# A change to a kernel

A Trainium2 kernel in raw Bass. Each change is traced through the code before it is run; then its result is given, and at the end why.

## The inputs

From the reference program:

~~~python
D_MODEL = 1024
BATCH = 1
SEQ = 256
DEPTH = 4
CTX_LEN = 256
GRID_W = 64
N_MIXERS = 3
EPS = 1e-6
NA_HEADS = 16
NA_HEAD_DIM = D_MODEL // NA_HEADS
NA_KH = 8
NA_KW = 16
NA_SCALE = NA_HEAD_DIM ** -0.5
RET_HEADS = 4
RET_QK_DIM = D_MODEL // RET_HEADS
RET_V_DIM = 2 * D_MODEL // RET_HEADS
RET_CHUNK = 128
ROPE_BASE = 10000.0
CONV_WIDTH = 31
FFN_HIDDEN = 2816
FFN_CONV_WIDTH = 3
N_NA_LAYERS = (DEPTH + 2) // 3
N_RET_LAYERS = (DEPTH + 1) // 3
N_CONV_LAYERS = DEPTH // 3
kernel_name = 'hybrid_na_retnet_conformer_dit'
F32 = jnp.float32
_drawn_inputs = setup_inputs
def setup_inputs(seed: int = 0) -> dict:
    key = jax.random.key(seed)
    ks = iter(jax.random.split(key, 48))
    D = D_MODEL
    def nrm(shape, scale):
        return jax.random.normal(next(ks), shape, F32) * scale
    base_logit = jnp.log(jnp.power(2.0, 5.0 + jnp.arange(RET_HEADS, dtype=F32)) - 1.0)
    return {
        'x': nrm((BATCH, SEQ, D), 1.0),
        'c': nrm((BATCH, D), 1.0),
        'ctx': nrm((BATCH, CTX_LEN, D), 1.0),
        'c_ctx': nrm((D,), 1.0),
        'ada_w': nrm((DEPTH, D, 6 * D), D ** -0.5),
        'ada_b': nrm((DEPTH, 6 * D), 0.02),
        'norm_mix': 1.0 + nrm((DEPTH, D), 0.1),
        'norm_ffn': 1.0 + nrm((DEPTH, D), 0.1),
        'na_w_qkv': nrm((N_NA_LAYERS, D, 3 * D), D ** -0.5),
        'na_w_o': nrm((N_NA_LAYERS, D, D), D ** -0.5),
        'na_q_gain': 1.0 + nrm((N_NA_LAYERS, NA_HEAD_DIM), 0.1),
        'na_k_gain': 1.0 + nrm((N_NA_LAYERS, NA_HEAD_DIM), 0.1),
        'na_rpb': nrm((N_NA_LAYERS, NA_HEADS, 2 * NA_KH - 1, 2 * NA_KW - 1), 0.1),
        'ret_w_q': nrm((N_RET_LAYERS, D, RET_HEADS * RET_QK_DIM), D ** -0.5),
        'ret_w_k': nrm((N_RET_LAYERS, D, RET_HEADS * RET_QK_DIM), D ** -0.5),
        'ret_w_v': nrm((N_RET_LAYERS, D, RET_HEADS * RET_V_DIM), D ** -0.5),
        'ret_w_g': nrm((N_RET_LAYERS, D, RET_HEADS * RET_V_DIM), D ** -0.5),
        'ret_w_o': nrm((N_RET_LAYERS, RET_HEADS * RET_V_DIM, D), (RET_HEADS * RET_V_DIM) ** -0.5),
        'ret_gn_gain': 1.0 + nrm((N_RET_LAYERS, RET_HEADS * RET_V_DIM), 0.1),
        'ret_decay_logit': base_logit + nrm((N_RET_LAYERS, 2, RET_HEADS), 0.1),
        'cv_w_pw1': nrm((N_CONV_LAYERS, D, 2 * D), D ** -0.5),
        'cv_b_pw1': nrm((N_CONV_LAYERS, 2 * D), 0.02),
        'cv_w_dw': nrm((N_CONV_LAYERS, CONV_WIDTH, D), CONV_WIDTH ** -0.5),
        'cv_b_dw': nrm((N_CONV_LAYERS, D), 0.02),
        'cv_ln_g': 1.0 + nrm((N_CONV_LAYERS, D), 0.1),
        'cv_ln_b': nrm((N_CONV_LAYERS, D), 0.02),
        'cv_w_pw2': nrm((N_CONV_LAYERS, D, D), D ** -0.5),
        'cv_b_pw2': nrm((N_CONV_LAYERS, D), 0.02),
        'ffn_w_up': nrm((DEPTH, D, 2 * FFN_HIDDEN), D ** -0.5),
        'ffn_w_dw': nrm((DEPTH, FFN_CONV_WIDTH, FFN_HIDDEN), FFN_CONV_WIDTH ** -0.5),
        'ffn_b_dw': nrm((DEPTH, FFN_HIDDEN), 0.02),
        'ffn_w_down': nrm((DEPTH, FFN_HIDDEN, D), FFN_HIDDEN ** -0.5),
    }
def setup_inputs(seed=0):
    import zlib
    import numpy as np
    out = dict(_drawn_inputs(seed))
    spreads = {}
    factors = {'na_q_gain': 4.091,
     'na_k_gain': 4.361,
     'na_rpb': 8.0,
     'cv_b_pw1': 8.0,
     'cv_b_dw': 8.0,
     'cv_ln_b': 8.0,
     'cv_b_pw2': 6.909,
     'ffn_b_dw': 3.375}
    for name, (base, spread) in spreads.items():
        noise = np.random.default_rng([zlib.crc32(name.encode()), seed]).standard_normal(out[name].shape)
        drawn = base * np.exp(spread * noise) if base else spread * noise
        out[name] = __import__('jax').numpy.asarray(drawn.astype(out[name].dtype))
    for name, factor in factors.items():
        out[name] = (out[name] * factor).astype(out[name].dtype)
    return out
~~~

## The kernel

This version passes the check below. Parts that the changes do not touch are left out, as marked.

~~~python
from contextlib import ExitStack
import numpy as np
import concourse.bass as bass
from concourse import mybir
F32 = mybir.dt.float32
F32R = mybir.dt.float32r
ALU = mybir.AluOpType
ACT = mybir.ActivationFunctionType
AX = mybir.AxisListType.X
P = 128
D = 1024
C = D // P
CTX = 256
SEQ = 256
T = CTX + SEQ
# ... lines 16 to 20 left out
CT = slice(0, CTX)
XT = slice(CTX, T)
NA_HEADS = 16
# ... lines 24 to 49 left out
MODS = 6 * D // P
FIRST_SLICES = 4
ADA_FIRST = FIRST_SLICES
# ... lines 53 to 62 stand in the diff
HALVED = (0, 2, 1, 1, 1, 2, 1, 0)
V_BANKS = (6, 7, 0, 1), (2, 3, 4, 5)
QKV_BANKS = (0, 1, 2, 3), (4, 5, 6, 7)
FAR = 1e30
class Step:
    def __init__(self, first, per=0, i=0):
        self.first, self.per, self.i = first, per, i
# ... lines 70 to 72 left out
    def ahead(self, k):
        return Step(self.first + k, self.per, self.i)
# ... lines 75 to 77 left out
    for layer in range(DEPTH):
# ... lines 79 to 143 left out
def build(nc, x, ada, weights, ada_in, ada_bias, gain, na_gain, rpb, na_mask, rope, decay, dist, gn_gain,
# ... lines 145 to 147 left out
    with ctx:
# ... lines 149 to 162 left out
        total = sb("total", [P, T])
        square = sb("square", [P, 2, T])
# ... lines 165 to 170 stand in the diff
        bias_ada = sb("bias_ada", [P, DEPTH, 6 * C])
# ... lines 172 to 182 left out
        one = sb("one", [P, P])
# ... lines 184 to 186 left out
        eps = sb("eps", [P, 1])
# ... lines 188 to 247 left out
        cond_ready = sem("cond_ready")
# ... lines 249 to 271 left out
        last_squared = sem("last_squared")
# ... lines 273 to 276 left out
        norm_summed = sem("norm_summed")
        ctx_made = sem("ctx_made")
        ctx_added = sem("ctx_added")
        norm_root = sem("norm_root")
        token_rstd = sem("token_rstd")
        norm_diagonal = sem("norm_diagonal")
        norm_rstd = sem("norm_rstd")
        scale_ready = sem("scale_ready")
        norm_scaled = sem("norm_scaled")
        h_hi = sem("h_hi")
        h_ready = sem("h_ready")
# ... lines 288 to 379 left out
        def upto(r, tok):
            return 2 * r + 1 if tok == CT or r == 2 * DEPTH - 1 else 2 * r + 2
# ... lines 382 to 388 left out
        def spread_bank(r, tok):
            return bank[7 if HALVED[r] and tok == XT else 5]
        def streams(tok):
            return 2 if tok == ALL else 1
        def shared(n):
            return ALONE <= n < IN_SLICES or any(p["hosts"] and p["cond_up"] <= n < p["cond_down"] for p in layers)
        def shared_before(n):
            return sum(shared(q) for q in range(n))
        def weighed(n):
            return 2 * (n + 1) - shared_before(n + 1)
# ... lines 399 to 404 stand in the diff
            return sum(len(qkv_blocks(q, n)) for q in range(0, layer, 3) for n in range(4)) \
                + sum(len(qkv_blocks(layer, n)) for n in range(y))
        def halves(tok):
            return ((1, XT),) if tok == XT else ((0, CT), (1, XT))
        FIRST_CONSTS = [(identity, ident), (ones, one)]
# ... lines 410 to 425 left out
        def _(sp):
# ... lines 427 to 458 left out
            for layer, p in enumerate(layers):
                done = 0
                if layer % 3 == 2:
                    refill_and_shift(p)
                    done = 2 * C
# ... lines 464 to 472 left out
        def _(pool):
# ... lines 474 to 481 left out
            def scale_weights(n, per=0, i=0):
                pool.wait_ge(cond_weighed, weighed(n) + per * i)
                w = cond_w[:, n % COND_SLOTS, :]
                g.tensor_tensor(w, w, cond[:, 0, :], ALU.mult).then_inc(cond_scaled, 1)
# ... lines 486 to 496 left out
            def pairs_staged(layer):
# ... lines 498 to 500 left out
                else:
                    pool.wait_ge(norm_summed, 2)
                    pool.wait_ge(ada_rows_made, 4)
                some = NA_HEADS // 2
                for half in range(2):
                    if half:
                        pool.wait_ge(rel_ready, 2 * j + 1)
                    for par in range(2):
                        for a in range(6):
                            at = (j * NA_HEADS + some * half) * RPB_H * RPB_W + (a + 5 - par) * RPB_W - 48
# ... lines 511 to 531 stand in the diff
                    if b < 2:
                        pool.wait_ge(inverted, h.u0 // 2 + n // 2 + 1)
                        g.tensor_scalar(prob[n % 6][:, CT], prob[n % 6][:, CT], rinv[:, n // 2 % 4, par:par + 1], None,
                                        ALU.mult).then_inc(narrow_scaled, 1)
                pool.wait_ge(p_turned, h.u0 + h.n)
            g.memset(csilu[:, :, :], 0.0).then_inc(c_ready, 1)
            g.memset(eps[:, :], EPS).then_inc(c_ready, 1)
# ... lines 539 to 544 left out
            for layer, p in enumerate(layers):
# ... lines 546 to 567 left out
                else:
                    pool.wait_ge(norm_summed, upto(r, XT))
                    g.dma_start(quad_in[:, :], quad).then_inc(quad_loaded, 16)
                    g.memset(U[:, :, :, 0:CONV_PAD], 0.0).then_inc(pads_cleared, 1)
                    g.memset(U[:, :, :, CTX + CONV_PAD:], 0.0).then_inc(pads_cleared, 1)
                    pool.wait_ge(pads_cleared, 2)
# ... lines 574 to 579 stand in the diff
                                        quad_one.unsqueeze(1).to_broadcast([P, 4 * QUADS[c], QUAD]),
                                        quad_in[:, diagonals].unsqueeze(2).to_broadcast([P, 4 * QUADS[c], QUAD]), ALU.mult)\
# ... lines 582 to 607 left out
        def _(pe):
            t = nc.tensor
            def idle_products(count, b=7):
                for n in range(count):
                    t.transpose(bank[b][:, 0:P], ident[:, :], ident[:, :])
# ... lines 613 to 620 left out
            def tile(index, static, groups, hi, lo, tok, ready=None):
                pe.wait_ge(tile_free, index + 1)
                dst, k, count = bank[static % 4], 0, sum(n for _, n in groups)
# ... lines 624 to 632 left out
            def two_tiles(index, steps, tok, ready):
                pe.wait_ge(tile_free, index + len(steps))
                pe.wait_ge(lo_split, steps[-1].n + 1)
                for k in range(C):
                    pe.wait_ge(h_ready, ready + k + 1)
# ... lines 638 to 642 left out
            def three_tiles(index, steps, ready, r):
# ... lines 644 to 649 left out
                pe.wait_ge(lo_split, steps[1].n + 1)
                for k in range(C):
                    pe.wait_ge(h_ready, ready + k + 1)
# ... lines 653 to 662 stand in the diff
                for k in range(C):
                    pe.wait_ge(h_ready, ready + C + k + 1)
                    for m in range(2):
                        last = three(bank[m][:, XT], steps[m], slice(P * k, P * k + P), Hhi[:, k, XT],
# ... lines 667 to 670 left out
            def last_halves(index, tiles, groups, hi, lo, r):
# ... lines 672 to 681 left out
                done = 0
                for m in tiles:
# ... lines 684 to 692 stand in the diff
                            k, done = k + 1, done + 1
                        last.then_inc(weights_used, 1)
            def ada_product(dst, k, moving):
                j = k % 4
# ... lines 697 to 702 stand in the diff
                             start=b == blocks[0], stop=False)
                pe.wait_ge(last_squared, upto(r, tok))
                for b in blocks:
                    last = t.matmul(bank[4][:, 2 * b:2 * b + 2], last_square[:, P * b:P * b + P], one[:, 0:2],
                                    start=False, stop=b == blocks[-1])
                last.then_inc(norm_summed, streams(tok))
            def first_norm_sum():
                for n, (done, c) in enumerate(((first_added, 3), (first_added_too, 7))):
                    pe.wait_ge(done, 3)
# ... lines 712 to 714 left out
                last.then_inc(norm_summed, 2)
            def first_slice(nth):
                if nth:
                    pe.wait_ge(rows_copied, nth)
                for k in range(C):
                    if k % 2 == 0:
                        pe.wait_ge(first_ada[4 * nth + k // 2], 16)
                    last = ada_product(bank[6], k, ada_raw[:, 4 * nth + k // 2, 512 * (k % 2):512 * (k % 2) + 512])
                last.then_inc(ada_rows_made, 1)
            def first_cols(nth):
# ... lines 725 to 727 left out
                for q in range(4):
# ... lines 729 to 735 stand in the diff
                for i, peeled_off in peeled(pe, count // 2):
                    for y in range(2):
                        for b in range(TB):
                            if not peeled_off:
                                pe.wait_ge(tile_free, tile0 + b + 1 + TB * (y - 1) + 2 * TB * i)
                            elif V_BANKS[y][b] < 4:
# ... lines 742 to 752 left out
            def na(layer, p):
# ... lines 754 to 794 left out
                def by_streams():
                    pe.wait_ge(tile_free, tile0 + 2)
                    for k in range(C):
                        if k % 2 == 0:
                            pe.wait_ge(lo_split, p["mix"] + k // 2 + 1)
                        pe.wait_ge(h_ready, p["mix_ready"] + k + 1)
# ... lines 801 to 808 stand in the diff
                        last = chunk_products(0, k, (2, 3))
# ... lines 810 to 829 left out
                def scores(n):
                    i, par, b = h.units[n]
                    keys = CT if b < 2 else ALL
                    half = slice(64 * par, 64 * par + 64)
# ... lines 834 to 891 left out
            def retention(p):
# ... lines 893 to 899 left out
                def scores(h):
                    for kb in range(TB):
# ... lines 902 to 905 left out
                        dst = bank[kb][:, :] if kb < 2 else bank[2][:, CTX * (kb - 2):CTX * (kb - 1)]
# ... lines 907 to 953 left out
            def conv(p):
                def gated(c):
                    steps = [Step(p["mix"] + 2 * c + m) for m in range(2)]
# ... lines 957 to 1005 left out
                t.matmul(bank[3][:, :], one[:, :], ln_rest, start=True, stop=True).then_inc(ln_rest_spread, 1)
                pe.wait_ge(ln_diagonal, 1)
                t.matmul(bank[4][:, :], one[:, :], diagonal[:, :], start=True, stop=True).then_inc(ln_spread, 1)
# ... lines 1009 to 1016 left out
            def ffn(layer, p):
                last_layer = layer == DEPTH - 1
                tok = XT if last_layer else ALL
# ... lines 1020 to 1028 stand in the diff
                        two_tiles(p["up_tile"], steps[:2], tok, p["ffn_ready"])
                    elif first:
                        three_tiles(p["up_tile"], steps[:3], p["ffn_ready"], r)
                    for m in range(4):
                        if not (first and m < (2 if last_layer else 3)):
                            tile(p["up_tile"] + m + 4 * i, m, [(steps[m], C)], Hhi, Hlo, tok)
# ... lines 1035 to 1042 left out
            for r in range(2):
                for k in range(C):
                    last = t.matmul(bank[2 * r + k // 4][:, P * (k % 4):P * (k % 4 + 1)],
                                    csilu[:, k, r:r + 1].to_broadcast([P, P]), ident[:, :], start=True, stop=True)
# ... lines 1047 to 1056 stand in the diff
                if layer % 3 == 0:
                    na(layer, p)
                elif layer % 3 == 1:
# ... lines 1060 to 1064 left out
        def _(act):
# ... lines 1066 to 1069 left out
            def split(st):
                st = st.ahead(LEAD)
                if not isinstance(st.n, int) or st.n < n_groups:
                    split_group(st)
# ... lines 1074 to 1076 left out
            def sum_products(n, per=0, i=0):
                nth = shared_before(n)
                act.wait_ge(cond_scaled, nth + 1 + per * i)
                w = cond_w[:, n % COND_SLOTS, :]
                a.activation(w, w, ACT.Copy, accum_out=cond_sum[:, n % COND_SLOTS, 0:1]).then_inc(cond_summed, 1)
            def reload(n, end, per=0, i=0):
                if n + COND_SLOTS < end:
                    if shared(n):
                        act.wait_ge(cond_summed, shared_before(n) + 1 + per * i)
                    else:
                        act.wait_ge(cond_weighed, weighed(n) + per * i)
                    load_weights(n + COND_SLOTS, per, i)
            def square_last(r, tok):
# ... lines 1090 to 1092 left out
                    act.wait_ge(tile_free, FREE0 + residual_end(r))
# ... lines 1094 to 1099 stand in the diff
            def high(r, half, first, end):
                k0 = 2 * C * r + (C * half if r < 2 * DEPTH - 1 else 0)
                hs = XT if half else CT
                for c in range(first, end):
                    act.wait_ge(norm_scaled, k0 + c + 1)
# ... lines 1105 to 1129 stand in the diff
                last_layer = layer == DEPTH - 1
# ... lines 1131 to 1143 left out
                def placed(y):
                    part = 1 - y // 2
                    tok = XT if len(qkv_blocks(layer, y)) == 2 else ALL
                    for c in range(4):
                        act.wait_ge(qk_turned, 4 * (4 * j + y) + c + 1)
                        a.activation(QK[:, C * part + 4 * (y % 2) + c, tok], bank[QKV_BANKS[y % 2][c]][:, tok], ACT.Copy,
                                     scale=qk_gain[:, j, part:part + 1]).then_inc(qk_placed, 1)
                def evict_v(y):
                    act.wait_ge(weights_used, p["v"] + 4 * y + 4)
                    for b in range(2, TB):
                        a.activation(V[:, b, 512 * y:512 * (y + 1)], bank[QKV_BANKS[y][b]][:, :], ACT.Copy)\
# ... lines 1155 to 1165 stand in the diff
                    for n in range(COND_SLOTS):
# ... lines 1167 to 1200 left out
                def exponentials(n):
# ... lines 1202 to 1206 left out
                    a.activation(prob[n % 6][:, keys], bank[n % 4][:, keys], ACT.Exp, bias=peak[:, n % 4:n % 4 + 1],
                                 scale=1.0 if b < 2 else -1.0, accum_out=psum_p[:, n // 2 % 4, par:par + 1]).then_inc(exped, 1)
# ... lines 1209 to 1222 left out
                        split(Step(p["v"] + 8 - late + LATE_SPLITS.index(s)))
# ... lines 1224 to 1231 stand in the diff
                act.dma_start(cvf, cv_filter).then_inc(cos_loaded, 16)
# ... lines 1233 to 1236 left out
                a.activation(small[:, 1, :], small[:, 0, :], ACT.Exp, scale=-1.0).then_inc(lg_step, 1)
                act.wait_ge(lg_step, 3)
                a.activation(small[:, 2, :], small[:, 1, :], ACT.Ln, bias=1.0).then_inc(lg_step, 1)
                def decays(h):
                    act.wait_ge(dist_loaded, 16 * (h + 1))
                    for way in range(2):
                        lg = log_gamma[:, RET_HEADS * way + h:RET_HEADS * way + h + 1]
                        a.activation(decay_t[:, way, :], decay_t[:, way, :], ACT.Exp, scale=lg).then_inc(decayed, 1)
# ... lines 1245 to 1262 left out
                for h in range(RET_HEADS):
# ... lines 1264 to 1270 left out
                    a.activation(sd4[:, :], mv[:, :, 1], ACT.Sqrt, bias=eps[:, :]).then_inc(gn_root, 1)
# ... lines 1272 to 1286 left out
                a.preload_act_table(ACT.Sqrt)
# ... lines 1288 to 1303 stand in the diff
                    if c >= 2:
# ... lines 1305 to 1312 stand in the diff
                        w = cvf[:, c, tap:tap + 1]
                        if n == 0:
                            if c >= 2:
                                act.wait_ge(taps_summed, c - 1)
                            a.activation(pooled[:, k, :].rearrange("p (s n) -> p s n", s=2), window, ACT.Copy, scale=w)\
# ... lines 1318 to 1322 left out
                        a.activation(products[:, i % PRODUCTS, :].rearrange("p (s n) -> p s n", s=2), window, ACT.Copy,
                                     scale=w).then_inc(product_made, 1)
# ... lines 1325 to 1335 left out
                for c in range(C):
                    act.wait_ge(ln_scaled, c + 1)
                    a.activation(hb[:, c % 2, :], hb[:, c % 2, :], ACT.Silu, bias=cvb[:, 4, c:c + 1],
                                 scale=cvb[:, 3, c:c + 1]).then_inc(ln_silu, 1)
# ... lines 1340 to 1342 left out
                a.preload_act_table(ACT.Sqrt)
                for m in range(1, C - 2):
                    split(Step(p["o"] + m))
# ... lines 1346 to 1352 stand in the diff
                for i in bodies(act, FC // 2):
                    for m in range(4):
# ... lines 1355 to 1357 left out
                        if m % 2 == 0:
                            a.activation(cv[:, k, tok], cv[:, k, tok], ACT.Gelu_apprx_tanh).then_inc(gelu_done, 1)
# ... lines 1360 to 1390 left out
            def first_high(c):
                for half, hs in halves(ALL):
                    act.wait_ge(norm_scaled, 2 * c + half + 1)
                    a.activation(Hhi[:, c, hs], ring[(2 * c + half) % 4][:, hs], ACT.Identity,
                                 bias=mod[:, 0, c, half:half + 1]).then_inc(h_hi, 1)
# ... lines 1396 to 1422 left out
        def _(dve):
# ... lines 1424 to 1428 left out
            def split(st):
                st = st.ahead(LEAD)
                if not isinstance(st.n, int) or st.n < n_groups:
                    split_group(st)
            mod_slices = mod[:, :, :, :].rearrange("p l c s -> p (l c) s")
            bias_slices = bias_ada[:, :, :].rearrange("p l c -> p (l c)")
            def weigh(n, scratch, per=0, i=0, follows=True):
                slot = n % COND_SLOTS
                dve.wait_ge(cond_loaded[slot], 16 * (n // COND_SLOTS + 1) + 16 * (per // COND_SLOTS) * i)
                if follows:
                    cond_store(n - COND_SLOTS, per, i)
                    dve.wait_ge(mod_ready, 4 * ADA_FIRST + n - COND_SLOTS + 1 + per * i)
                w = cond_w[:, slot, :]
                first = weighed(n - 1) if n else 0
                for q, r in enumerate((1,) if shared(n) else (0, 1)):
                    if first + q:
                        dve.wait_ge(cond_weighed, first + q + per * i)
                    last = v.scalar_tensor_tensor(scratch, w, 1.0, cond[:, r, :],
                                                  ALU.mult, ALU.mult, accum_out=cond_sum[:, slot, r:r + 1])
                    last.then_inc(cond_weighed, 1)
# ... lines 1449 to 1457 left out
            def cond_flush(end):
                for n in range(end - COND_SLOTS, end):
                    cond_store(n)
# ... lines 1461 to 1473 stand in the diff
                v.scalar_tensor_tensor(scale[:, part, :, :],
                                       mod[:, layer % 2, C * (3 * part + 1):C * (3 * part + 2), :],
                                       1.0, gains[:, layer, part, :].unsqueeze(2).to_broadcast([P, C, 2]),
                                       ALU.add, ALU.mult).then_inc(scale_ready, 1)
                dve.wait_ge(scale_ready, r + 1)
            def normed_chunks(r, half, first, end):
                layer, part = r // 2, r % 2
                hs = XT if half else CT
                ready = layers[layer]["ffn_ready" if part else "mix_ready"]
                ready += C * half if r < 2 * DEPTH - 1 else 0
                def low(c):
                    dve.wait_ge(h_hi, ready + c + 1)
                    v.scalar_tensor_tensor(Hlo[:, c, hs], ring[c % 4][:, hs],
                                           mod[:, layer % 2, 3 * C * part + c, half:half + 1],
                                           Hhi[:, c, hs].bitcast(F32), ALU.add, ALU.subtract).then_inc(h_ready, 1)
                if first == 0:
                    dve.wait_ge(norm_rstd, upto(r, XT if half else CT))
                for c in range(first, end):
# ... lines 1492 to 1502 stand in the diff
                normed_chunks(r, 1, 0, C)
            def first_store(nth):
# ... lines 1505 to 1516 left out
                done = scale_ready if nth == FIRST_SLICES - 1 else first_scaled
# ... lines 1518 to 1521 left out
            def first_chunk(c, between=()):
                for half, hs in halves(ALL):
# ... lines 1524 to 1526 left out
                    v.scalar_tensor_tensor(ring[n % 4][:, hs], X[:, c, hs], scale[:, 0, c, half:half + 1],
                                           spread_bank(0, ALL)[:, hs], ALU.mult, ALU.mult).then_inc(norm_scaled, 1)
                for st in between:
                    split(st)
                for half, hs in halves(ALL):
                    n = 2 * c + half
                    dve.wait_ge(h_hi, n + 1)
                    v.scalar_tensor_tensor(Hlo[:, c, hs], ring[n % 4][:, hs], mod[:, 0, c, half:half + 1],
                                           Hhi[:, c, hs].bitcast(F32), ALU.add, ALU.subtract).then_inc(h_ready, 1)
            def norm_halves(r, tiles, add_half, following):
# ... lines 1537 to 1542 left out
                invert_root(r, CT)
# ... lines 1544 to 1557 stand in the diff
                normed_chunks(r, 1, 0, C)
            def add_half(layer, part):
                def add(m, src, half, hs, done):
                    v.scalar_tensor_tensor(X[:, m, hs], src[:, hs], mod[:, layer % 2, C * (3 * part + 2) + m, half:half + 1],
                                           X[:, m, hs], ALU.mult, ALU.add).then_inc(done, 1)
                return add
            def residual(layer, part, src, m, tok):
                for half, hs in halves(tok):
                    gate = mod[:, layer % 2, bass.ds(C * (3 * part + 2) + m, 1), half]
# ... lines 1567 to 1590 left out
            def na(layer, p):
                j = layer // 3
                last_layer = layer == DEPTH - 1
                scratch = hb[:, :, :].rearrange("p k t -> p (k t)")
                def by_heads(rows):
                    return rows.rearrange("p (h d) -> p h d", d=NA_HD)
                def normed_rows(y):
# ... lines 1598 to 1604 left out
                    v.reciprocal(roots, roots).then_inc(qk_rstd, 1)
# ... lines 1606 to 1611 left out
                def evict_v(y):
# ... lines 1613 to 1615 left out
                    dve.wait_ge(v_made, 4 * j + 2 * y + 2)
# ... lines 1617 to 1624 stand in the diff
                for y in range(4):
                    normed_rows(y)
                    for quarter in range(4):
                        split(Step(p["mix"] + 4 * (y + 1) + quarter))
                        hosts(y + 1, quarter)
# ... lines 1630 to 1638 left out
                def peaks(n):
# ... lines 1640 to 1642 left out
                    if b >= 2:
                        at = CTX + (2 * i + par) * 6 * GRID_W + (2 * GRID_W if b == 2 else 0)
                        bias = bass.AP(rel_flat[:, :].tensor, rel_flat[:, :].offset,
# ... lines 1646 to 1670 left out
                def out_low(n):
                    i, stream = h.ends[n]
                    hs = XT if stream else CT
# ... lines 1674 to 1778 left out
            def conv(p):
# ... lines 1780 to 1792 left out
                def gate(c):
                    k = c % 2
                    dve.wait_ge(glu_sigmoid, c + 1)
                    if c >= 2:
                        dve.wait_ge(u_shifted[k], COPIES * (c // 2))
                    pair = glu_s[:, k, :].rearrange("p (s n) -> p s n", s=2)
                    v.scalar_tensor_tensor(U[:, k, :, inside], bank[2 * k][:, :].rearrange("p (s n) -> p s n", s=2),
                                           cvb[:, 0, c:c + 1], pair, ALU.add, ALU.mult).then_inc(tile_free, 1)
# ... lines 1801 to 1809 stand in the diff
                    for n, tap in enumerate(taps):
                        w = cvf[:, c, tap:tap + 1]
                        acc = sums[n % 2]
                        if n < 2:
                            v.tensor_scalar(acc, U[:, k, :, tap:tap + CTX], w, None, ALU.mult).then_inc(tap_done, 1)
                        else:
                            dve.wait_ge(tap_done, done + n - 1)
# ... lines 1817 to 1824 stand in the diff
                            add_pe_taps(c - 1)
                    if c == C - 2:
# ... lines 1827 to 1832 stand in the diff
                split(steps[0])
# ... lines 1834 to 1839 left out
                v.tensor_scalar(ln_shift, bank[0][:, :], -1.0, cvb[:, 2, C - 1:C], ALU.mult, ALU.add).then_inc(ln_shifted, 1)
                for c in range(5, C - 1):
# ... lines 1842 to 1844 left out
                    v.tensor_tensor(root[:, :], root[:, :], LN_SQUARES[c], ALU.add).then_inc(ln_added_too, 1)
                dve.wait_ge(ln_added, 3)
                dve.wait_ge(ln_added_too, 2)
                v.tensor_tensor(root[:, :], root[:, :], total[:, :], ALU.add).then_inc(ln_added_too, 1)
# ... lines 1849 to 1875 left out
                def low(c):
                    dve.wait_ge(h_hi, p["o_ready"] + c + 1)
                    v.tensor_tensor(Hlo[:, c, :], hb[:, c % 2, :], Hhi[:, c, :].bitcast(F32), ALU.subtract)\
                        .then_inc(h_ready, 1)
# ... lines 1880 to 1902 left out
                def add(c, src, half, hs, done):
# ... lines 1904 to 1907 left out
                    dve.wait_ge(cv_y, c + 2 * half + 1)
                    add_half(2, 0)(c, glu_s[:, c % 2, :], half, hs, done)
                norm_halves(5, (C - 2, C - 1), add, [Step(p["o"] + C - 2 + n) for n in range(2)])
            def ffn(layer, p):
# ... lines 1912 to 1914 left out
                for i, first in peeled(dve, FC // 2):
# ... lines 1916 to 1921 stand in the diff
                            c3 = cv[:, k, :].rearrange("p (s n) -> p s n", s=2)[:, s0:2, :]
                            f = fff[:, layer, bass.ds(j, 1), :]
                            dve.wait_ge(g_ready, FC * layer + k + 1 + 2 * i)
                            v.tensor_scalar(c3, u3, f[:, 0, 1:2], f[:, 0, 3:4], ALU.mult, ALU.add).then_inc(ffn_tap, 1)
                            dve.wait_ge(ffn_tap, 2 * FC * layer + 2 * k + 1 + 4 * i)
                            v.scalar_tensor_tensor(c3[:, :, 1:], u3[:, :, :-1], f[:, 0, 0:1], c3[:, :, 1:],
                                                   ALU.mult, ALU.add).then_inc(ffn_tap, 1)
# ... lines 1929 to 1935 stand in the diff
                                .then_inc(tile_free, 1)
# ... lines 1937 to 1997 left out
    for layer in range(DEPTH):
# ... lines 1999 to 2022 left out
        first = max(0, CONV_W // 2 - 2 * QUADS[c])
# ... lines 2024 to 2040 left out
    ahead, back = u - P - p, p + 3 * P - u
# ... lines 2042 to 2081 left out
~~~

## The check

Each version is built for the chip and then run in the instruction-level simulator with its race detector on. The run must end, and the outputs must be finite and agree with the reference within bounds. A version can fail by a data race, a semaphore race, a deadlock, NaN or inf, wrong values, a read of memory that it has not written, or a refusal by the build. The simulator fills memory that was never written with NaN and refuses most reads of bytes that still belong to an earlier tile.

## Change 1, to the kernel above

~~~diff
--- before.py
+++ after.py
@@ -53,10 +53,11 @@
 QUAD = P // 4
 COND_SLOTS = 3
 PER_LAP = 3
-IN_SLICES = 4 * 5
-IN_OUT = 4
+HOSTED = ((0, 0, 0, 0), (0, 1, 1, 1), (1, 1, 1, 0), (1, 1, 1, 1), (1, 1, 1, 1), (1, 1, 1, 1))
+IN_SLICES = sum(map(sum, HOSTED))
+IN_OUT = 6
 IN_MIX = IN_SLICES + IN_OUT
-ALONE = 2
+ALONE = sum(HOSTED[1]) + sum(HOSTED[2])
 V_LATE = 2
 LATE_SPLITS = (5, 9)
 IN_DOWN = ((0, 0, 1, 1) + tuple(range(2, 21)), tuple(g for g in range(20) if g % 4 != 3))
@@ -165,6 +166,7 @@
         root = sb("root", [P, T])
         last_square = root
         diagonal = root
+        rstd = root
         token_root = sb("token_root", [P, 2 * TB])
         mod = sb("mod", [P, 2, 6 * C, 2])
         scale = sb("scale", [P, 2, C, 2])
@@ -399,6 +401,9 @@
         def in_down(layer, group):
             p = layers[layer]
             return [p["cond_down"] + q for q, g in enumerate(IN_DOWN[layer > 0]) if g == group] if p["hosts"] else []
+        def hosted_in(y, quarter):
+            first = sum(map(sum, HOSTED[:y])) + sum(HOSTED[y][:quarter])
+            return range(first, first + HOSTED[y][quarter])
         def qkv_blocks(layer, y):
             return (2, 3) if layer == DEPTH - 1 and y in (2, 3) else (0, 1, 2, 3)
         def qk_blocks_before(layer, y):
@@ -511,21 +516,17 @@
                             src = bass.AP(rpb.tensor, at, [[1, GRID_W], [RPB_H * RPB_W, some], [1, GRID_W]])
                             dst = rel_in[:, :, :].rearrange("p (h a) k -> p h a k", a=6)
                             g.dma_start(dst[64 * par:64 * par + 64, :, a, :], src).then_inc(rel_loaded, 16)
-                    if half and layer == 0:
-                        pool.wait_ge(cond_ready, 2)
-                        scale_weights(ALONE)
                     pool.wait_ge(rel_loaded, 16 * 12 * (2 * j + half + 1))
                     if half == 0:
                         pool.wait_ge(const_loaded, CONSTS_IN)
                     for q in range(some):
-                        if half and layer == 0 and q % 2 == 0:
-                            scale_weights(ALONE + 1 + q // 2)
                         last = g.tensor_tensor(rel[:, some * half + q, :, :], rel_in[:, 6 * q:6 * q + 6, ::-1],
                                                mask[:, None, :].to_broadcast([P, 6, GRID_W]), ALU.add)
                     last.then_inc(rel_ready, 1)
                 pool.wait_ge(rel_ready, 2 * j + 2)
                 if layer == 0:
-                    for n in range(ALONE + 1 + some // 2, IN_SLICES):
+                    pool.wait_ge(cond_ready, 2)
+                    for n in range(ALONE, IN_SLICES):
                         scale_weights(n)
                 h = Heads(layer)
                 for n, (i, par, b) in enumerate(h.units):
@@ -574,6 +575,7 @@
                     g.memset(shifted[3 * QUAD:P, (C - 1) % 2, :, :, SPAN - 1:SPAN], 0.0).then_inc(pads_cleared, 1)
                     pool.wait_ge(pads_cleared, 3)
                     pool.wait_ge(quad_loaded, 16)
+                    pool.wait_ge(h_ready, p["mix_ready"] + 2 * C)
                     for c in range(C):
                         diagonals = slice(DIAGONALS[c], DIAGONALS[c + 1])
                         g.tensor_tensor(taps_diagonal[:, diagonals, :],
@@ -653,10 +655,8 @@
                     for m in range(2):
                         three(bank[m][:, CT], steps[m], slice(P * k, P * k + P), Hhi[:, k, CT], Hlo[:, k, CT],
                               k == 0, k == C - 1)
-                    if r and k == 4:
+                    if k == 4:
                         norm_sum(r, XT)
-                    if r and k == 6:
-                        norm_spread(r, XT)
                 pe.wait_ge(tile_free, index + 3)
                 pe.wait_ge(lo_split, steps[2].n + 1)
                 third(CT)
@@ -684,9 +684,9 @@
                     k = 0
                     for st, n in groups[m]:
                         for q in range(n):
-                            if done == 5:
+                            if done == (5 if r % 2 else C):
                                 norm_sum(r, CT)
-                            if done == 10:
+                            if done == (10 if r % 2 else C + 5):
                                 norm_spread(r, CT)
                             last = three(bank[9 - m][:, XT], st, slice(P * q, P * q + P), hi[:, k, XT],
                                          lo[:, k, XT], k == 0, k == count - 1)
@@ -697,6 +697,12 @@
                 return t.matmul(dst[QUAD * j:QUAD * (j + 1), :], csilu[:, k, :], moving, start=k < 4, stop=k >= 4)
             def norm_sum(r, tok):
                 pe.wait_ge(sum_step, sum_first(r + 1) - (2 if tok == CT and HALVED[r] == 2 else 0))
+                if tok == XT:
+                    dst = spread_bank(r, XT)[:, XT]
+                    t.matmul(dst, one[:, :], total[:, XT], start=True, stop=False)
+                    pe.wait_ge(last_squared, upto(r, XT))
+                    t.matmul(dst, one[:, :], last_square[:, XT], start=False, stop=True).then_inc(norm_summed, 1)
+                    return
                 blocks = token_blocks(tok)
                 for b in blocks:
                     t.matmul(bank[4][:, 2 * b:2 * b + 2], total[:, P * b:P * b + P], one[:, 0:2],
@@ -729,7 +735,7 @@
                     last = t.transpose(bank[7][:, P * q:P * q + P], first_rows[:, P * q:P * q + P], ident[:, :])
                 last.then_inc(cols_made, 1)
             def norm_spread(r, tok):
-                pe.wait_ge(norm_diagonal, upto(r, tok))
+                pe.wait_ge(norm_diagonal, r + 1)
                 t.matmul(spread_bank(r, tok)[:, tok], one[:, :], diagonal[:, tok], start=True, stop=True)\
                     .then_inc(norm_rstd, streams(tok))
             def tokens_major(first, count, tile0):
@@ -801,8 +807,6 @@
                         chunk_products(0, k, (0, 1))
                         if k == 4:
                             norm_sum(2 * layer, XT)
-                        if k == 6:
-                            norm_spread(2 * layer, XT)
                     pe.wait_ge(tile_free, tile0 + 4)
                     for k in range(C):
                         pe.wait_ge(h_ready, p["mix_ready"] + C + k + 1)
@@ -1020,9 +1024,7 @@
                 r = 2 * layer + 1
                 if last_layer:
                     norm_sum(r, tok)
-                    idle_products(8)
-                    norm_spread(r, tok)
-                    idle_products(10)
+                    idle_products(18)
                 for i, first in peeled(pe, FC // 2):
                     steps = [Step(p["up"] + m, 4, i) for m in range(4)]
                     if first and last_layer:
@@ -1047,10 +1049,8 @@
                 last.then_inc(cond_spread, 1)
             idle_products(6)
             first_norm_sum()
-            idle_products(10)
+            first_slice(0)
             norm_spread(0, ALL)
-            first_slice(0)
-            idle_products(6)
             first_cols(0)
             pe.wait_ge(cond_ready, 2)
             for layer, p in enumerate(layers):
@@ -1094,6 +1094,10 @@
                 a.activation(last_square[:, tok], X[:, C - 1, tok], ACT.Square).then_inc(last_squared, streams(tok))
             def root_of_norm(r, tok):
                 act.wait_ge(norm_summed, upto(r, tok))
+                if tok == XT:
+                    a.activation(rstd[:, XT], spread_bank(r, XT)[:, XT], ACT.Sqrt, bias=eps[:, :], scale=1.0 / D)\
+                        .then_inc(norm_root, 1)
+                    return
                 cols = slice(2 * token_blocks(tok)[0], 2 * token_blocks(tok)[-1] + 2)
                 a.activation(token_root[:, cols], bank[4][:, cols], ACT.Sqrt, bias=eps[:, :], scale=1.0 / D)\
                     .then_inc(norm_root, streams(tok))
@@ -1105,25 +1109,30 @@
                     a.activation(Hhi[:, c, hs], ring[c % 4][:, hs], ACT.Identity,
                                  bias=mod[:, r // 2 % 2, 3 * C * (r % 2) + c, half:half + 1]).then_inc(h_hi, 1)
             def norm_apply(r, following):
+                table = ACT.Gelu_apprx_tanh if r % 2 else ACT.Sigmoid if r == 4 else None
                 if not HALVED[r]:
                     square_last(r, XT)
                     root_of_norm(r, XT)
+                    a.preload_act_table(table)
                     high(r, 1, 0, C)
                     return
                 if r % 2:
                     split(following[0])
                 square_last(r, CT)
                 root_of_norm(r, CT)
-                high(r, 0, 0, 2)
+                high(r, 0, 0, 4 if r % 2 else 2)
                 if r % 2 == 0:
                     split(following[0])
+                    high(r, 0, 2, 4)
                 square_last(r, XT)
-                high(r, 0, 2, 5)
+                high(r, 0, 4, 6)
                 split(following[1])
-                high(r, 0, 5, C)
+                high(r, 0, 6, C)
                 for st in following[2:]:
                     split(st)
                 root_of_norm(r, XT)
+                if table:
+                    a.preload_act_table(table)
                 high(r, 1, 0, C)
             def na(layer, p):
                 j = layer // 3
@@ -1155,11 +1164,11 @@
                             .then_inc(v_made, 1)
                 def hosts(y, quarter):
                     if layer == 0:
-                        n = 4 * (y - 1) + quarter
-                        if n > ALONE:
-                            sum_products(n - 1)
-                        if n:
-                            reload(n - 1, p["cond_end"])
+                        for n in hosted_in(y, quarter):
+                            if n > ALONE:
+                                sum_products(n - 1)
+                            if n:
+                                reload(n - 1, p["cond_end"])
                 if layer:
                     a.preload_act_table(ACT.Sqrt)
                 else:
@@ -1224,8 +1233,10 @@
                 a.preload_act_table(ACT.Sqrt)
                 for m in range(C if last_layer else C - 2):
                     split(Step(p["o"] + m))
-                    if layer == 0 and 1 <= m <= IN_OUT:
+                    if layer == 0 and 1 <= m < IN_OUT:
                         reload(IN_SLICES + m - 1, p["cond_end"])
+                if layer == 0:
+                    reload(IN_MIX - 1, p["cond_end"])
             def retention(p):
                 act.wait_ge(weights_used, p["mix"])
                 act.dma_start(cos_sin[:, :, :], rope).then_inc(cos_loaded, 16)
@@ -1288,16 +1299,19 @@
                 for m in range(2 * C - 2):
                     split(Step(p["o"] + m))
             def conv(p):
-                a.preload_act_table(ACT.Sigmoid)
                 act.wait_ge(cos_loaded, 32)
                 for c in range(C):
                     k = c % 2
                     steps = [Step(p["mix"] + 2 * c + m) for m in range(2)]
+                    if c == 0:
+                        split(steps[0])
                     act.wait_ge(weights_used, steps[1].n + 1)
                     a.activation(glu_s[:, k, :], bank[2 * k + 1][:, :], ACT.Sigmoid,
                                  bias=cvb[:, 1, c:c + 1]).then_inc(glu_sigmoid, 1)
-                    if c < 2 or c == C - 1:
+                    if c == C - 1:
                         split(steps[0])
+                    if c == 0:
+                        split(steps[1])
                     act.wait_ge(tile_free, FREE0 + p["mix_tile"] + 2 * c + 1)
                     if c == 0:
                         act.wait_ge(pads_cleared, 2)
@@ -1305,8 +1319,10 @@
                         act.wait_ge(conv_done, c - 1)
                     for g, n in copies_by_act(c):
                         shift_copy(act, c, g, n)
-                    if c < C - 1:
-                        for m in range(1 if c < 2 else 0, 2):
+                    if c == 0:
+                        split(steps[1].ahead(1))
+                    elif c < C - 1:
+                        for m in range(1 if c == 1 else 0, 2):
                             split(steps[m])
                     for n, tap in enumerate(pool_taps[c]):
                         window = U[:, k, :, tap:tap + CTX]
@@ -1346,7 +1362,6 @@
             def ffn(layer, p):
                 last_layer = layer == DEPTH - 1
                 tok = XT if last_layer else ALL
-                a.preload_act_table(ACT.Gelu_apprx_tanh)
                 if layer and p["hosts"]:
                     for n in range(COND_SLOTS):
                         load_weights(p["cond_up"] + n)
@@ -1461,13 +1476,16 @@
             def invert_root(r, tok):
                 b0, b1 = token_blocks(tok)[0], token_blocks(tok)[-1] + 1
                 dve.wait_ge(norm_root, upto(r, tok))
+                if tok == XT:
+                    v.reciprocal(rstd[:, XT], rstd[:, XT]).then_inc(norm_rstd, 1)
+                    return
                 v.reciprocal(token_root[:, 2 * b0:2 * b1], token_root[:, 2 * b0:2 * b1])\
-                    .then_inc(token_rstd, streams(tok))
-                dve.wait_ge(token_rstd, upto(r, tok))
+                    .then_inc(token_rstd, 1)
+                dve.wait_ge(token_rstd, r + 1)
                 v.tensor_tensor(diagonal[:, tok].rearrange("p (b n) -> p b n", n=P),
                                 ident[:, None, :].to_broadcast([P, b1 - b0, P]),
                                 token_root[:, 2 * b0:2 * b1:2].unsqueeze(2).to_broadcast([P, b1 - b0, P]), ALU.mult)\
-                    .then_inc(norm_diagonal, streams(tok))
+                    .then_inc(norm_diagonal, 1)
             def norm_scale(r):
                 layer, part = r // 2, r % 2
                 dve.wait_ge(mod_ready, MODS * layer + (5 if part else 2) * C)
@@ -1492,11 +1510,11 @@
                     if c >= 4:
                         dve.wait_ge(h_ready, ready + c - 3)
                     v.scalar_tensor_tensor(ring[c % 4][:, hs], X[:, c, hs], scale[:, part, c, half:half + 1],
-                                           spread_bank(r, hs)[:, hs], ALU.mult, ALU.mult).then_inc(norm_scaled, 1)
-                    if c:
+                                           rstd[:, hs] if half else spread_bank(r, hs)[:, hs], ALU.mult, ALU.mult)\
+                        .then_inc(norm_scaled, 1)
+                    if c > first:
                         low(c - 1)
-                if end == C:
-                    low(C - 1)
+                low(end - 1)
             def norm_apply(r):
                 norm_scale(r)
                 invert_root(r, XT)
@@ -1544,14 +1562,14 @@
                 if len(tiles) == 2:
                     dve.wait_ge(weights_used, following[0].n + 1)
                     add_half(tiles[0], bank[7], 1, XT, tile_free)
-                normed_chunks(r, 0, 0, 2)
+                normed_chunks(r, 0, 0, 4 if r % 2 else 2)
                 if r % 2 == 0:
                     split(following[0])
+                    normed_chunks(r, 0, 2, 4)
                 dve.wait_ge(weights_used, following[1].n + 1)
                 add_half(tiles[-1], bank[6], 1, XT, tile_free)
-                normed_chunks(r, 0, 2, 6)
+                normed_chunks(r, 0, 4, C)
                 split(following[1])
-                normed_chunks(r, 0, 6, C)
                 for st in following[2:]:
                     split(st)
                 invert_root(r, XT)
@@ -1617,8 +1635,8 @@
                     dve.sem_inc(tile_free, 2)
                 def hosts(y, quarter):
                     if layer == 0:
-                        n = 4 * (y - 1) + quarter
-                        weigh(n, scratch, follows=n >= COND_SLOTS)
+                        for n in hosted_in(y, quarter):
+                            weigh(n, scratch, follows=n >= COND_SLOTS)
                 for q in range(1, 4):
                     split(Step(p["mix"] + q))
                 late = V_LATE if layer == 0 else 0
@@ -1801,9 +1819,9 @@
                 for c in range(C - 1):
                     k = c % 2
                     steps = [Step(p["mix"] + 2 * c + m) for m in range(2)]
-                    gate(c)
                     if c == 0:
                         split(steps[0])
+                    gate(c)
                     dve.wait_ge(tile_free, FREE0 + p["mix_tile"] + 2 * c + 1)
                     dve.sem_inc(tile_free, 1)
                     done, taps = taps_before[c], dve_taps[c]
@@ -1817,8 +1835,8 @@
                             v.scalar_tensor_tensor(z4[:, k, :, :] if n == len(taps) // 2 * 2 - 1 else acc,
                                                    U[:, k, :, tap:tap + CTX], w, acc, ALU.mult, ALU.add)\
                                 .then_inc(tap_done, 1)
-                        if n == (1 if c == 1 else 3) and c or n == 6:
-                            split(steps[1 if n == 6 else 0])
+                        if n == 3 and c != 1 or n == 6 and c:
+                            split(steps[1 if n == 6 or c == 0 else 0])
                         if n == 2 and c == 2:
                             add_pe_taps(0)
                         if n == 8 and c > 1:
@@ -1827,6 +1845,8 @@
                         gate(C - 1)
                     dve.wait_ge(tap_done, done + len(taps))
                     v.tensor_tensor(odd[:, k, :], odd[:, k, :], bank[4][:, :], ALU.add).then_inc(tap_done, 1)
+                    if c == 0:
+                        split(steps[1].ahead(1))
                 dve.wait_ge(tile_free, FREE0 + p["mix_tile"] + 2 * C - 1)
                 dve.sem_inc(tile_free, 1)
                 steps = [Step(p["mix"] + 2 * C - 2 + m) for m in range(2)]
@@ -1916,6 +1936,8 @@
                     for m in range(4):
                         st = Step(p["up"] + m, 4, i)
                         k, j = m // 2, m // 2 + 2 * i
+                        if first and m == 0:
+                            split(st)
                         dve.wait_ge(weights_used, st.n + 1)
                         if m % 2 == 0:
                             u3 = bank[m][:, :].rearrange("p (s n) -> p s n", s=2)[:, s0:2, :]
@@ -1929,7 +1951,8 @@
                             dve.wait_ge(ffn_tap, 2 * FC * layer + 2 * k + 2 + 4 * i)
                             v.scalar_tensor_tensor(c3[:, :, :-1], u3[:, :, 1:], f[:, 0, 2:3], c3[:, :, :-1],
                                                    ALU.mult, ALU.add).then_inc(tile_free, 1)
-                            split(st)
+                            if not (first and m == 0):
+                                split(st)
                         else:
                             dve.wait_ge(gelu_done, FC * layer + k + 1 + 2 * i)
                             v.tensor_tensor(cv[:, k, tok], cv[:, k, tok], bank[m][:, tok], ALU.mult)\
~~~

### Trace

1. The diff in order.
 - Constants: `HOSTED` table; `IN_SLICES`, `IN_OUT` and `ALONE` change.
 - `rstd = root`, a third alias of the SBUF tile `root`; `hosted_in`.
 - Pool: `scale_weights` moves after the rel tables; a wait on `h_ready` is added before `taps_diagonal`.
 - PE: `three_tiles`, `last_halves`, `norm_sum`, `norm_spread`, `by_streams`, the ffn start and the startup order (banks 4, 5, 6, 7).
 - ACT: `root_of_norm`, `norm_apply`, `hosts`, the reload tail, conv split order, table preloads.
 - DVE: `invert_root`, `normed_chunks`, `norm_halves`, `hosts`, conv and ffn split order.

2. Constants. The row sums are 0, 3, 3, 4, 4, 4, so `IN_SLICES` = 18, `IN_OUT` = 6 and `ALONE` = 6. `IN_MIX` = 18 + 6 = 24, against 20 + 4 = 24 before, so later slice numbers stand. `hosted_in(1,1)` = {0}, `(2,0)` = {3}, `(3,0)` = {6}, `(5,3)` = {17}. Every slice comes once and in order.

3. Can slot reuse stall in `hosts`? At n = 1 ACT does `reload(0)`, which loads slice 3 once `cond_weighed` reaches 2; DVE weighed slice 0 a quarter earlier. At n = 7 ACT does `sum_products(6)`, which waits `cond_scaled` 1; Pool scales slice 6 after `weighed(6)` = 14 − 1 = 13, which is 12 from six unshared slices plus 1. DVE delivers that in `weigh(6)`, where only r = 1 runs. At n = 17 ACT sums 16 and reloads 16. The handling of slice 17 is in left-out lines; the printed formulas keep the same boundary relation. No cycle.

4. Can Pool arrive too late? It now finishes both rel halves first. Their waits are `norm_summed` 2, `ada_rows_made` 4, `rel_loaded`, `const_loaded` and `rel_ready`. None comes from a hosted sum, so ACT only waits longer. `cond_ready` 2 is still awaited before the first scale.

5. Reload tail. m = 1..5 gives `reload(18)` to `reload(22)`, and the line after the loop gives `reload(23)` = `IN_MIX - 1`. In layer 0 the loop has C − 2 = 6 trips, so the old bound m ≤ 6 would have missed 23; the extra line covers it. The DVE weighing of these six is left out.

6. New XT sum. `t.matmul(dst, one, total[:, XT], start=True...)` followed by `last_square` with start=False leaves the total on every partition, since `one` spreads ones as in `norm_spread`. ACT takes the root with scale 1/D and eps, and DVE inverts in place. The value equals the old diagonal spread. The output is 256 fp32 columns, 1 KiB in one bank, and a single accumulation group. The Trainium skill's PSUM page has `first_mm` clear written-bits for the whole bank; bank 7 or 5 holds no other open group then, because CT sums are in bank 4.

7. Is bank 7 still being read by DVE when `norm_sum(r, XT)` writes it earlier? `add_half(tiles[0], bank[7], 1, XT, ...)` makes X chunk C − 2, which `total` includes; PE waits `sum_step` before the first matmul, so that read precedes it. For one-tile norms only bank 6 is read. After the sum, ACT reads bank 7 and DVE multiplies only after it; PE's XT products wait `h_ready`, which follows. For r = 7 the bank is 5 while `idle_products` use bank 7. Ordered by those chains.

8. Root lifetime. `last_square[:, XT]` is read by PE; ACT overwrites it after `norm_summed`. DVE inverts after `norm_root`. `normed_chunks` half 1 waits `norm_rstd` at `upto(r, XT)`, which the reciprocal itself increments, closing the same-engine read-after-write. CT columns hold the diagonal and are disjoint. In conv Pool now waits `mix_ready + 2 * C`, so whatever storage `taps_diagonal` shares is not overwritten before all normed chunks are made. The next `square_last` depends on a later residual, which follows these chunks.

9. Counts. r = 0 with ALL: `norm_summed`, `norm_root` and `norm_rstd` +2; `token_rstd` and `norm_diagonal` +1, awaited at 1. r = 3: CT raises the three to 7 and XT to 8; the token pair reaches 4 = r + 1. r = 7: XT only, 15, and `upto(7, XT)` = 15. `norm_rstd` now has PE and DVE as incrementers, but DVE's XT increment comes after its own wait on the CT one, and PE's next CT increment follows the full normed half. No increment can stand in for another.

10. Does k == 4 deadlock? PE waits `h_ready` for chunk 4, then `last_squared` XT. ACT squares XT after chunks 0..3 and before 4; DVE adds the XT tile after chunks 0..3 and before 4. PE has already finished that tile in `last_halves`. For even r `norm_sum` CT sits at done = 8 and spread at 13; the ffn down tile is longer, FC products. For odd r 5 and 10 remain, within 16. Every spread is issued.

11. Chunk pipeline. Even r: (0,2), (2,4), (4,8) on both engines; odd: (0,4), (4,8). Each call ends with `low(end - 1)`, so no low is skipped or doubled. At c = 4 the wait is `ready + 1`, already given. DVE's `split(following[1])` now follows chunks 6 and 7, which need ACT's high after ACT's own split; the earlier DVE split is already done. `split_group` is left out, but no printed wait closes a loop.

12. Conv splits. ACT c = 0: groups 0, 1, 2; c = 1: group 3; later pairs are whole. DVE c = 0: 0 before the gate, 1 at n = 3, 2 at the end; c = 1: 3 at n = 6; c = 2 to 6: n = 3 and 6. The orders agree and no group repeats. Ffn m = 0 splits before its tap chain, once.

13. Tables and startup. Sqrt is used before the preload of Sigmoid for r = 4 or Gelu for odd r; Identity and Copy follow, which the Trainium skill's ScalarE page lists as fillers. `None` would be preloaded only for r = 0, which the printed startup handles through `first_high`. `first_slice(0)` ahead of `norm_spread(0, ALL)` waits only for its loads and writes bank 6, apart from bank 5.

14. Weighing: the riskiest new access is the long-lived `rstd` in `root`, closed by the `norm_rstd` waits and the residual chain. Nothing printed fails; the remaining doubt is left-out users of `root` and the hidden slice bookkeeping. A pass is forecast.

Verdict before the run: it passes the check (chance of passing: 77 in 100).

### Result

The version passed the check. It also gave the right result on a Trainium2 chip.

## Why change 1 passed

A near version deadlocked:

~~~text
DeadlockException: Deadlock detected!
simulate(): machine quiescent with 41 timeline(s) still parked — deadlock:
  core 0 I-14183: parked on SemWait { wait: SyncWait { sync_type: semaphore, id: 121, ant_name: Some("cond_loaded2"), wait_mode: sem_ge_imm, wait_value: Some(144), wait_reg: None }, receive_overhead_ns: 11 }
  core 0 I-17496: parked on SemWait { wait: SyncWait { sync_type: semaphore, id: 139, ant_name: Some("weights_used"), wait_mode: sem_ge_reg, wait_value: None, wait_reg: Some("SP_tmp_152") }, receive_overhead_ns: 0 }
[cut]
~~~

From that version to this one:

~~~diff
--- before.py
+++ after.py
@@ -1234,6 +1234,8 @@
                 for m in range(C if last_layer else C - 2):
                     split(Step(p["o"] + m))
-                    if layer == 0 and 1 <= m <= IN_OUT:
+                    if layer == 0 and 1 <= m < IN_OUT:
                         reload(IN_SLICES + m - 1, p["cond_end"])
+                if layer == 0:
+                    reload(IN_MIX - 1, p["cond_end"])
             def retention(p):
                 act.wait_ge(weights_used, p["mix"])
~~~

The easiest place to break is the `reload` chain in layer 0. The change sets `IN_OUT = 6`, while `for m in range(C if last_layer else C - 2)` runs m = 0 to 5. The starting kernel used `IN_OUT = 4`, so all four reloads fitted in its six trips.

In the near version `1 <= m <= IN_OUT` reaches only m = 5, giving `reload(18)` to `reload(22)`. `reload(23)` never runs, and it is the call that reaches `load_weights(n + COND_SLOTS, ...)` for slice 26, in slot 26 % 3 = 2. `weigh` waits `16 * (n // COND_SLOTS + 1)`, which for n = 26 is 16 * 9 = 144. The message shows that wait: `cond_loaded2`, `wait_value: Some(144)`. Of the slices of slot 2, only 26 gives 144 by this formula when `per` is 0. The parked `weights_used` wait is likely a consequence.

This version runs m = 1 to 5 in the loop and then `reload(IN_MIX - 1, p["cond_end"])`, which is `reload(23)`. The deciding rule comes from the code: a semaphore wait needs its increments, and every slice weighed must have been loaded. The body of `load_weights` and the call that weighs slice 26 are left out, but the message agrees with the count.

The trace in hindsight. The forecast was right. Step 5 decided it: six trips, "the old bound m ≤ 6 would have missed 23; the extra line covers it". The near version's deadlock confirms that count.

Step 11 is false in one detail: "(4,8) on both engines". DVE runs `normed_chunks(r, 0, 4, C)`, but ACT runs `high(r, 0, 4, 6)`, then `split(following[1])`, then `high(r, 0, 6, C)`.

Step 3 (slice 17), step 5 (weighing of the last six), step 8 (storage that `taps_diagonal` may share), step 11 (`split_group`) and step 13 (`None` for r = 0) rested on left-out lines. The simulator pass found no fault from these doubts in its run, and the separate chip run gave the right result.

To carry over. When a change raises a count that spreads loads over a loop, compare the new count with the loop's trips and find the load behind the last semaphore value awaited.
